# A change to a kernel

A Trainium2 kernel in raw Bass. Each change is traced through the code before it is run; then its result is given, and at the end why.

## The inputs

From the reference program:

~~~python
D_MODEL = 1024
BATCH = 1
SEQ = 512
DEPTH = 2
A_HEADS = 4
A_DK = 64
A_DV = 64
B_HEADS = 8
B_GROUPS = 2
B_HPG = B_HEADS // B_GROUPS
B_DH = 64
C_HEADS = 4
C_DH = 64
MIX_WIDTH = A_HEADS * A_DV + B_HEADS * B_DH + C_HEADS * C_DH
D_FF = 4 * D_MODEL
ROPE_THETA = 500000.0
ROT_DIM = B_DH // 4
EPS = 1e-6
NEG_BIG = -1e30
POS_BIG = 1e30
TINY = 1e-30
HGRN_CHUNK = 64
CMP_BLOCK = 32
CMP_STRIDE = 16
CMP_HIDDEN = 128
SEL_BLOCK = 64
SEL_TOPK = 16
WINDOW = 512
NSA_QBLOCK = 64
FOX_QBLOCK = 128
IN_SPLIT = (
    A_HEADS * A_DK, A_HEADS * A_DK, A_HEADS * A_DV, A_HEADS * A_DV,
    B_HEADS * B_DH,
    B_GROUPS * B_DH, B_GROUPS * B_DH,
    B_GROUPS * B_DH, B_GROUPS * B_DH,
    B_GROUPS * B_DH, B_GROUPS * B_DH,
    3 * B_HEADS,
    C_HEADS * C_DH, C_HEADS * C_DH, C_HEADS * C_DH, C_HEADS,
)
IN_WIDTH = sum(IN_SPLIT)
GRID_W = 64
Q_BLOCK = 128
A_HEAD_DIM = 64
A_ROT = A_HEAD_DIM // 4
A_Q = A_HEADS * 2 * A_HEAD_DIM
A_K = A_HEADS * 2 * A_HEAD_DIM
B_NOPE = 64
def setup_inputs(seed=0):
    out = dict(first_inputs(seed))
    for name, value in second_inputs(seed + 1).items():
        if name != "x":
            out[name + "_2"] = value
    return out
def setup_inputs(seed=0):
    import zlib
    import numpy as np
    out = dict(_drawn_inputs(seed))
    spreads = {}
    factors = {'hgrn_lb_logits': 2.873,
     'hgrn_onorm_g': 4.092,
     'nsa_qn_g': 8.0,
     'nsa_kn_g': 8.0,
     'nsa_cmp_pos': 5.445,
     'fox_qn_g': 5.579,
     'fox_kn_g': 6.067,
     'fox_fb': 27.41,
     'even_lam_q1_2': 7.242,
     'even_lam_k1_2': 8.0,
     'even_lam_q2_2': 8.0,
     'even_lam_k2_2': 6.391,
     'even_subln_g_2': 33.202,
     'even_q_norm_g_2': 8.0,
     'even_w_uq_2': 2.927,
     'even_kv_norm_g_2': 8.0,
     'odd_rel_bias_2': 43.86,
     'b_router_group_2': 6.918,
     'b_router_expert_2': 20.98}
    for name, (base, spread) in spreads.items():
        noise = np.random.default_rng([zlib.crc32(name.encode()), seed]).standard_normal(out[name].shape)
        drawn = base * np.exp(spread * noise) if base else spread * noise
        out[name] = jnp.asarray(drawn.astype(out[name].dtype))
    for name, factor in factors.items():
        out[name] = (out[name] * factor).astype(out[name].dtype)
    return out
~~~

## The kernel

This version passes the check below. Parts that the changes do not touch are left out, as marked.

~~~python
import math
from contextlib import ExitStack
import concourse.bass as bass
from concourse import mybir
F32 = mybir.dt.float32
F32R = mybir.dt.float32r
U32 = mybir.dt.uint32
ALU = mybir.AluOpType
ACT = mybir.ActivationFunctionType
AX = mybir.AxisListType
ADD, SUB, MUL, MAX, MIN = ALU.add, ALU.subtract, ALU.mult, ALU.max, ALU.min
NEG = -1e30
TINY = 1e-30
S, D = 512, 1024
# ... lines 15 to 19 left out
ALPHA = 4 ** 0.25
# ... lines 21 to 26 left out
NCONST = _o
# ... lines 28 to 58 left out
    tok = 2 * (128 * np.arange(4)[None, :, None] + p[:, None, None]) + np.arange(2)[None, None, :]
# ... lines 60 to 87 left out
    reciprocal = tensor_copy = memset = bn_stats = bn_aggr = max = max_index = tensor_single_scalar = _none
# ... lines 89 to 91 left out
        self.S, self.real, self.e, self.seen = S, real, Null(), {}
# ... lines 93 to 95 left out
    def wait_ge(self, name, *key):
        sig = self.S[name]
        if self.counting:
            return
        value = sig.at[key]
        if self.seen.get(name, 0) < value:
            self.seen[name] = value
            self.real.wait_ge(sig.h, value)
# ... lines 104 to 110 left out
    def then(self, name, inst, *key):
        key = key or ("step", self.S[name].n)
        inst.then_inc(*self.S[name](*key))
        self.wait_ge(name, *key)
# ... lines 115 to 121 left out
def bc(ap, axis, n):
    a = ap.unsqueeze(axis)
    sh = list(a.shape)
    sh[axis] = n
    return a.broadcast_to(sh)
# ... lines 127 to 131 left out
def mm(e, out, pairs, start=True, stop=True, skip=False):
# ... lines 133 to 136 left out
class Kern:
    def __init__(self, nc, ctx, A, out, scr):
        self.nc, self.A, self.out, self.xd, self.yd, self.tab = nc, A, out, scr["xd"], scr["yd"], scr["tab"]
        self.total = 52900
# ... lines 141 to 145 left out
        self.bank = [ctx.enter_context(nc.psum_tensor(f"ps{i}", [128, 512], F32)) for i in range(8)]
        self.osem = {n: ctx.enter_context(nc.semaphore("over_" + n)) for n in
                     ("idx", "w", "row", "gath", "turn", "xt", "up", "sig", "v", "down", "y", "out")}
        self.S = Sigs(nc, ctx)
        self.pe, self.dve, self.act = Eng(self.S, nc.tensor), Eng(self.S, nc.vector), Eng(self.S, nc.scalar)
        self.pool, self.sp = Eng(self.S, nc.gpsimd), Eng(self.S, nc.sync)
        self.top = self.pieces = 0
        self.layout()
    def m(self, off, n, parts=128, p0=0):
# ... lines 155 to 161 stand in the diff
        return self.rounded[off, n][:, :]
    def halves(self, off):
        return [self.r(off + 2048 * i, 2048).rearrange("p (k n) -> p k n", k=4) for i in range(2)]
    def block(self, off):
        hs = self.halves(off)
        return lambda kk: hs[kk // 4][:, kk % 4, :]
# ... lines 168 to 172 left out
    def layout(self):
        self.X = self.m(self.alloc(4096), 4096).rearrange("p (t n) -> p t n", t=4)
        self.HTo = self.alloc(4096)
        self.HT = self.m(self.HTo, 4096).rearrange("p (k n) -> p k n", k=8)
        self.slots = [self.alloc(4096) for _ in range(3)]
        self.spare = self.alloc(4096)
# ... lines 179 to 182 left out
        self.ident = const("ident")
# ... lines 184 to 196 left out
        A = self.A
        pairs = [(self.m(co, NCONST), A["c_main"])]
# ... lines 199 to 224 left out
        self.chunks, self.where, self.before, self.freed = weight_chunks(self.A), {}, {}, {}
# ... lines 226 to 252 left out
        sp = self.sp
# ... lines 254 to 273 left out
def dram_chunk(src, k, cols, parts=128):
    c0, n = cols
# ... lines 276 to 331 left out
        self.K, self.S, self.name, self.prev = K, K.S, name, prev.name if prev else None
# ... lines 333 to 348 left out
        K = self.K
# ... lines 350 to 358 left out
        K, S = self.K, self.S
# ... lines 360 to 369 left out
        K = self.K
# ... lines 371 to 376 left out
        K, S = self.K, self.S
# ... lines 378 to 398 left out
class Turn(Stage):
    def __init__(self, K, name, prev, lo, src=None, gain=None, scratch=0):
        self.lo, self.src, self.gain, self.scratch = lo, src, gain, scratch
        super().__init__(K, name, prev)
    def setup(self):
        K = self.K
# ... lines 405 to 416 left out
        K, S = self.K, self.S
# ... lines 418 to 432 left out
        K, S = self.K, self.S
# ... lines 434 to 453 left out
        def high(u):
            act.wait_ge("nx_gain", self.name, u)
            act.e.activation(self.place(self.hr, u), self.gained(u), ACT.Copy).then_inc(*S["nx_hi"](self.name, u))
# ... lines 457 to 462 left out
    def dve(self, dve):
        K, S = self.K, self.S
# ... lines 465 to 481 left out
        v.reciprocal(self.ss, self.ss).then_inc(*S["nx_norm"](self.name, "rec"))
# ... lines 483 to 489 left out
        def low(u):
            dve.wait_ge("nx_hi", self.name, u)
            v.tensor_tensor(self.place(self.lr, u), self.gained(u), self.place(self.hr, u).bitcast(F32),
                            SUB).then_inc(*S["nx_lo"](self.name, u))
# ... lines 494 to 498 left out
class Job:
    def __init__(self, mode, n, chunk, hi, lo, group, first=True, last=True, acts=None, dves=None):
        self.mode, self.n, self.chunk, self.hi, self.lo = mode, n, chunk, hi, lo
        self.group, self.first, self.last, self.acts, self.dves = group, first, last, acts, dves
class Dense(Stage):
    DEPTH = 4
    BANKS = ("dn_ev_a", "dn_ev_v")
    def __init__(self, K, name, prev, jobs, entered=None):
        self.jobs, self.entered = jobs, entered or (prev.name if prev else None)
        super().__init__(K, name, prev)
    def setup(self):
        K = self.K
# ... lines 511 to 513 left out
        for i, (job, kk) in enumerate(self.plan):
            if kk == 7:
                K.frees(job.chunk, "dn_lo", self.p0 + i)
    def piece(self, i):
        K = self.K
        job, kk = self.plan[i]
# ... lines 520 to 522 left out
    def acc(self, job, j):
        return self.K.bank[4 * (job.group % 2) + j]
    def pe(self, pe):
        S = self.S
        pe.wait_end(self.entered)
        for i, (job, kk) in enumerate(self.plan):
            pe.wait_ge("dn_lo", self.p0 + i)
            if kk == 0 and job.first and job.group >= 2:
                for j in range(4):
                    pe.wait_any(self.BANKS, self.name, job.group - 2, j)
            _, wh, wl = self.piece(i)
            self.ready(pe, job, kk)
            xh, xl = job.hi(kk), job.lo(kk)
# ... lines 536 to 542 stand in the diff
            r.then_inc(*S["dn_mm"](self.p0 + i))
            self.pe_beside(pe, i)
    def act(self, act):
        for i in range(3):
            self.high(act, i)
        act.wait_end(self.entered)
        for i, (job, kk) in enumerate(self.plan):
# ... lines 550 to 556 left out
    def high(self, act, i):
        job, kk = self.plan[i]
        w, wh, _ = self.piece(i)
        self.K.wait_weights(act, job.chunk)
        if self.p0 + i >= 4:
            act.wait_ge("dn_mm", self.p0 + i - 4)
        act.e.activation(wh, w, ACT.Copy).then_inc(*self.S["dn_hi"](self.p0 + i))
# ... lines 564 to 567 left out
        for i, (job, kk) in enumerate(self.plan):
# ... lines 569 to 575 left out
    def low(self, dve, i):
        w, wh, wl = self.piece(i)
        dve.wait_ge("dn_hi", self.p0 + i)
        dve.e.tensor_tensor(wl, w, wh.bitcast(F32), SUB).then_inc(*self.S["dn_lo"](self.p0 + i))
# ... lines 580 to 588 left out
        K = self.K
        K.load_weights(K.names.index(self.jobs[-1].chunk))
def copies(dst, view=lambda ps: ps):
    def acts(act, st, job, j, ps):
        if j % 2 == 0:
            act.e.activation(dst(j), view(ps), ACT.Copy).then_inc(*st.S["dn_ev_a"](st.name, job.group, j))
# ... lines 595 to 598 left out
def adds(K, n, alpha=None):
    def dves(dve, st, job, j, ps):
        x = K.X[:, j, 512 * n:512 * n + 512]
        if alpha is None:
            r = dve.e.tensor_tensor(x, x, ps, ADD)
        else:
            r = dve.e.scalar_tensor_tensor(x, x, alpha, ps, MUL, ADD)
        r.then_inc(*st.S["dn_ev_v"](st.name, job.group, j))
    return {"dves": dves}
def head_norm(K, act, dve, name, key, x, n, d, gain, sq, ss):
    S, e = K.S, (act or dve).e
# ... lines 610 to 636 left out
        base = K.L0
        self.l = l
        self.PJ = K.m(base, 4 * 2588).rearrange("p (t n) -> p t n", t=4)
        self.MIXo = base + 4 * 2588
        self.MIX = K.m(self.MIXo, 4096).rearrange("p (t n) -> p t n", t=4)
# ... lines 642 to 647 left out
        self.F = F
        hi, lo = K.block(K.HTo), K.block(F.MIXo)
        jobs = []
        for g, c0 in enumerate(PROJ):
# ... lines 652 to 661 left out
        F, S = self.F, self.S
# ... lines 663 to 670 left out
        F, K, v, jj = self.F, self.K, dve.e, j - 2
# ... lines 672 to 687 left out
        K, F = self.K, self.F
# ... lines 689 to 693 left out
        for g, c0 in enumerate(PROJ):
# ... lines 695 to 707 left out
        K, units, going = self.K, self.units(), []
# ... lines 709 to 733 left out
        self.K, self.F, self.S, self.sid = K, F, K.S, ("np", F.l)
# ... lines 735 to 745 left out
        self.hr = K.m(H0 + 1104, 256).rearrange("p (g i n) -> p g i n", g=2, i=4)
# ... lines 747 to 753 left out
        K, S, l = self.K, self.S, self.F.l
# ... lines 755 to 760 left out
        K, F, S, l = self.K, self.F, self.S, self.F.l
# ... lines 762 to 820 left out
        K, F, S, l = self.K, self.F, self.S, self.F.l
# ... lines 822 to 847 left out
        K, F, S, l, v = self.K, self.F, self.S, self.F.l, dve.e
# ... lines 849 to 913 left out
        self.F, self.N = F, N
        super().__init__(K, name, prev)
    def setup(self):
        K, F = self.K, self.F
        M, W = F.MIXo, F.W
        self.pairs = ((F.T1, F.Kt), tuple(K.m(M + 1024 * i, 1024).rearrange("p (j n) -> p j n", j=2) for i in range(2)))
# ... lines 920 to 927 left out
        K, F, S, sid = self.K, self.F, self.S, self.name
# ... lines 929 to 976 left out
        F, S, sid = self.F, self.S, self.name
# ... lines 978 to 995 left out
        K = self.K
# ... lines 997 to 1000 left out
        F, S, sid, v = self.F, self.S, self.name, dve.e
# ... lines 1002 to 1018 left out
        K, F, S, sid, v = self.K, self.F, self.S, self.name, dve.e
# ... lines 1020 to 1066 left out
class Unit:
    def __init__(self, q, k, nk, mask, v, dv, group, col, first, last, ready=None):
        self.q, self.k, self.nk, self.mask, self.v, self.dv = q, k, nk, mask, v, dv
        self.group, self.col, self.first, self.last, self.ready = group, col, first, last, ready
class Attention(Stage):
    SB, TB, OB = (0, 1, 2), (3, 4), (5, 6, 7)
    def rings(self, off):
        K = self.K
        self.Sb, self.Eb, self.Tb, self.Mb = (
            [K.m(off + 512 * i, 512) for i in r] for r in (range(3), range(3, 7), range(7, 10), range(10, 12)))
    SIZE = 12 * 512
# ... lines 1078 to 1082 left out
    def out(self, g):
        return self.K.bank[self.OB[g % len(self.OB)]]
# ... lines 1085 to 1088 left out
    def dve_first(self, dve):
        pass
    def bias(self, dve, u):
        return self.units[u].mask
    def finish(self, dve, g):
        pass
    def pe_step(self, pe, u):
        pass
    def act_step(self, act, u):
        pass
    def pe(self, pe):
        K, S, sid = self.K, self.S, self.name
# ... lines 1101 to 1124 left out
    def act(self, act):
        K, S, sid = self.K, self.S, self.name
        act.wait_end(self.prev)
        self.act_first(act)
        for ph, u in lagged(len(self.units), 0, 2):
            w = self.units[u]
            if ph == 0:
# ... lines 1132 to 1136 left out
                act.e.activation(self.Eb[u % 4][:, 0:w.nk], src[:, 0:w.nk], ACT.Exp, bias=self.negm(u),
                                 scale=-1.0 if w.mask is not None else 1.0,
# ... lines 1139 to 1145 left out
    def dve(self, dve):
        K, S, sid, v = self.K, self.S, self.name, dve.e
        dve.wait_end(self.prev)
        self.dve_first(dve)
        for ph, u in lagged(len(self.units), 0, 2, 6):
            w = self.units[u]
            if ph == 0:
                s = K.bank[self.SB[u % 3]][:, 0:w.nk]
                if w.mask is not None:
                    m = self.bias(dve, u)
                    dve.wait_ge("at_qk", sid, u)
# ... lines 1157 to 1160 left out
                else:
                    dve.wait_ge("at_qk", sid, u)
                    r = v.tensor_reduce(self.negm(u), s, AX.X, MAX, negate=True)
                r.then_inc(*S["at_max"](sid, u))
# ... lines 1165 to 1175 left out
class Pair:
    def __init__(self, terms, nk, mask, v, group, col, end):
        self.terms, self.nk, self.mask, self.v, self.group, self.col, self.end = terms, nk, mask, v, group, col, end
def three(qh, ql, kh, kl):
    return (qh, kh), (ql, kh), (qh, kl)
class Pairs(Stage):
    RINGS = 14 * 512
    def rings(self, off, scores=0, turned=4, exps=8):
        K = self.K
# ... lines 1185 to 1194 left out
    def turn_bank(self, h):
        return self.K.bank[4 + h]
    def out(self, g):
        return self.K.bank[6 + g % 2]
    def pe_first(self, pe):
        pass
    def act_first(self, act):
# ... lines 1202 to 1207 stand in the diff
        return self.pairs[p].mask[h]
    def weight(self, dve, p):
        r = self.sums(p)
        dve.then("pa_w", dve.e.reciprocal(r, r))
    def pe(self, pe):
        K, S, sid = self.K, self.S, self.name
        pe.wait_end(self.prev)
        self.pe_first(pe)
        opened = set()
# ... lines 1217 to 1222 stand in the diff
                for i in range(3):
                    for h in range(2):
                        q, k = w.terms[h][i]
                        r = pe.e.matmul(self.score_bank(p, h)[:, 0:w.nk], q, k, start=i == 0, stop=i == 2)
                        if i == 2:
                            r.then_inc(*S["pa_qk"](sid, p, h))
# ... lines 1229 to 1240 stand in the diff
                        pe.wait_ge("pa_lo", sid, w.group - 2)
                    first = not self.pe_group(pe, w.group)
                    opened.add(w.group)
                else:
                    first = False
                pe.wait_ge("pa_ea", sid, p)
                pe.wait_ge("pa_ev", sid, p)
# ... lines 1248 to 1254 left out
    def act(self, act):
        K, S, sid = self.K, self.S, self.name
        act.wait_end(self.prev)
        self.act_first(act)
        for ph, p in lagged(len(self.pairs), 0, 2, 4):
            w = self.pairs[p]
            if ph == 0:
                for h in range(2):
                    act.wait_ge("pa_max", sid, p, h)
                    if p >= 3:
                        act.wait_ge("pa_turn", sid, p - 3, h)
                    act.e.activation(self.Eb[p % 3][h][:, 0:w.nk], self.Sb[p % 2][h][:, 0:w.nk], ACT.Exp,
                                     bias=self.negm(p, h), scale=-1.0,
                                     accum_out=self.sums(p, h)).then_inc(*S["pa_exp"](sid, p, h))
            elif ph == 1:
                act.wait_ge("pa_turn", sid, p, 0)
                if p >= 2:
# ... lines 1272 to 1277 stand in the diff
    def dve(self, dve):
        K, S, sid, v = self.K, self.S, self.name, dve.e
        dve.wait_end(self.prev)
        self.dve_first(dve)
        for ph, p in lagged(len(self.pairs), 0, 1, 2, 4):
            w = self.pairs[p]
            if ph == 0:
                for h in range(2):
# ... lines 1286 to 1289 left out
                    v.tensor_tensor_reduce(self.Sb[p % 2][h][:, 0:w.nk], self.score_bank(p, h)[:, 0:w.nk],
                                           m[:, 0:w.nk], -1.0, 3e38, ADD, MIN,
                                           self.negm(p, h)).then_inc(*S["pa_max"](sid, p, h))
# ... lines 1293 to 1298 left out
            elif ph == 2:
                dve.wait_ge("pa_turn", sid, p, 1)
                if p >= 2:
# ... lines 1302 to 1311 stand in the diff
        super().__init__(K, name, prev)
    def setup(self):
        K, F, N = self.K, self.F, self.N
        self.rings(F.W)
        self.SUM = K.m(K.HTo + 3072 + 256, 128)
# ... lines 1317 to 1319 left out
        self.hr, self.lr = K.halves(K.HTo), K.halves(F.MIXo)
        self.pairs = []
        for i in range(4):
            for t in range(4):
                for kind in range(2):
                    nk, c = 128 * (t + 1), slice(128 * t, 128 * t + 128)
                    terms = []
                    for g in range(2):
                        rows = slice(64 * g, 64 * g + 64)
                        terms.append(three(N.QH[rows, i, c], N.QL[rows, i, c], N.KH[rows, kind, 0:nk],
                                           N.KL[rows, kind, 0:nk]))
                    mask = K.cmask[:, 384 - 128 * t:512]
                    vc = (1408, 1664)[kind]
                    self.pairs.append(Pair(terms, nk, (mask, mask),
                                           lambda g, j, vc=vc: F.PJ[:, j, vc + 64 * g:vc + 64 * g + 64], i, 128 * t,
                                           t == 3 and kind == 1))
# ... lines 1336 to 1342 stand in the diff
        K, S, sid, N = self.K, self.S, self.name, self.N
        for t in range(4):
            for h in range(4):
                for gg in range(2):
                    rows, c = slice(64 * gg, 64 * gg + 64), slice(128 * t, 128 * t + 128)
# ... lines 1348 to 1363 left out
    def pe_group(self, pe, i):
        rows = slice(32 * i, 32 * i + 32)
# ... lines 1366 to 1371 left out
    def act_first(self, act):
        K, S, sid = self.K, self.S, self.name
        for b in range(2):
            act.wait_ge("ac_p", sid, "hgrn", b)
            act.e.activation(self.hr[0][:, b, :], K.bank[6 + b][:, :], ACT.Copy).then_inc(*S["ac_a"](sid, "hgrn", b))
        act.wait_ge("ac_v", sid, "sub")
        act.e.activation(self.ce()[:, :, :, 0:31], self.ce()[:, :, :, 0:31], ACT.Exp).then_inc(*S["ac_a"](sid, "exp"))
        for gg in range(2):
            act.wait_ge("ac_p", sid, "turn", gg)
            act.e.activation(self.PT[:, gg], K.bank[2 + gg][:, :].rearrange("p (t n) -> p t n", t=4),
                             ACT.Copy).then_inc(*S["ac_a"](sid, "turn", gg))
    def dve_first(self, dve):
        K, S, sid, v, mx = self.K, self.S, self.name, dve.e, self.mx
        c = self.ce()[:, :, :, 0:31]
        dve.then("ac_v", v.memset(self.CE, 0.0))
        dve.wait_ge("ac_p", sid, "qk")
        for gg in range(2):
            ps = K.bank[gg][:, :].rearrange("p (t h n) -> p t h n", t=4, h=4)
            for t in range(4):
                r = v.tensor_tensor(c[:, t, 4 * gg:4 * gg + 4, :], ps[:, t, :, 0:31], bc(K.cmadd[:, t, 0:31], 1, 4), ADD)
        dve.then("ac_v", r)
        dve.then("ac_v", v.tensor_reduce(mx, c, AX.X, MAX))
        v.tensor_tensor(c, c, bc(mx, 3, 31), SUB).then_inc(*S["ac_v"](sid, "sub"))
        for b in range(2):
            dve.wait_ge("ac_a", sid, "hgrn", b)
            v.tensor_tensor(self.lr[0][:, b, :], K.bank[6 + b][:, :], self.hr[0][:, b, :].bitcast(F32),
                            SUB).then_inc(*S["ac_v"](sid, "hgrn", b))
        dve.wait_ge("ac_a", sid, "exp")
        for t in range(4):
            r = v.tensor_tensor(c[:, t], c[:, t], bc(K.cmmul[:, t, 0:31], 1, 8), MUL)
        dve.then("ac_v", r)
        dve.then("ac_v", v.tensor_reduce(mx, c, AX.X, ADD))
        dve.then("ac_v", v.tensor_scalar(mx, mx, TINY, None, MAX))
        dve.then("ac_v", v.reciprocal(mx, mx))
        dve.then("ac_v", v.tensor_tensor(mx, mx, self.N.gs[:, :, 0:8], MUL))
        v.tensor_tensor(c, c, bc(mx, 3, 31), MUL).then_inc(*S["ac_v"](sid, "p"))
# ... lines 1408 to 1412 left out
class Fox(Pairs):
    def __init__(self, K, name, prev, F):
        self.F = F
        super().__init__(K, name, prev)
    def setup(self):
        K, F = self.K, self.F
# ... lines 1419 to 1426 left out
        self.SUM = K.m(z0 + 48, 32)
        self.Mb = [K.m(K.L0 + 2588 * (1 + i) + 512, 512) for i in range(2)]
        self.hr, self.lr = K.halves(K.HTo), K.halves(F.MIXo)
        self.pairs = []
        for hp in range(2):
            for t in range(4):
                nk, c = 128 * (t + 1), slice(128 * t, 128 * t + 128)
                rows = [slice(64 * h, 64 * h + 64) for h in range(2)]
                terms = [three(self.QH[r, hp, c], self.QL[r, hp, c], self.KH[r, hp, 0:nk], self.KL[r, hp, 0:nk])
                         for r in rows]
                vc = 2328 + 128 * hp
                self.pairs.append(Pair(terms, nk, None, lambda h, j, vc=vc: F.PJ[:, j, vc + 64 * h:vc + 64 * h + 64],
                                       hp, 128 * t, t == 3))
# ... lines 1440 to 1446 stand in the diff
        for t in range(4):
            for i in range(4):
                r = pe.e.transpose(K.bank[t][:, 128 * i:128 * i + 128], F.PJ[:, t, 1816 + 128 * i:1944 + 128 * i], K.ident)
# ... lines 1450 to 1465 left out
        pe.wait_ge("fx_v", sid, "kl", 3)
        pe.wait_ge("fx_v", sid, "cq")
        pe.wait_ge("fx_a", sid, "nc", 3)
    def act_first(self, act):
        K, S, sid = self.K, self.S, self.name
# ... lines 1471 to 1474 left out
        for t in range(4):
            act.wait_ge("fx_p", sid, "turn", t)
            ps, c = K.bank[t][:, :].rearrange("p (i n) -> p i n", i=4), slice(128 * t, 128 * t + 128)
            act.e.activation(self.QH[:, :, c], ps[:, 0:2, :], ACT.Copy, scale=0.125).then_inc(*S["fx_a"](sid, "q", t))
            act.e.activation(self.KH[:, :, c], ps[:, 2:4, :], ACT.Copy).then_inc(*S["fx_a"](sid, "k", t))
        for h in range(4):
            act.wait_ge("fx_p", sid, "nc", h)
            act.e.activation(self.NC[:, h, :], K.bank[5 + h % 2][:, :], ACT.Copy, scale=-1.0).then_inc(*S["fx_a"](sid, "nc", h))
    def dve_first(self, dve):
        K, F, S, sid, v = self.K, self.F, self.S, self.name, dve.e
        z, lf = self.z, self.lf
        dve.then("fx_v", v.tensor_tensor(z.rearrange("p (t h) -> p t h", t=4), F.PJ[:, :, 2584:2588],
                                         bc(K.g[F.l]["fb"], 1, 4), ADD))
        dve.then("fx_v", v.tensor_scalar(lf, z, -1.0, None, MUL))
        v.tensor_tensor(lf, lf, z, MIN).then_inc(*S["fx_v"](sid, "min"))
        dve.wait_ge("fx_a", sid, "exp")
        v.tensor_scalar(lf, lf, 1.0, None, ADD).then_inc(*S["fx_v"](sid, "one"))
        dve.then("fx_v", v.tensor_scalar(z, z, 0.0, None, MIN))
        dve.wait_ge("fx_a", sid, "ln")
        dve.then("fx_v", v.tensor_tensor(lf, z, lf, SUB), sid, "lf")
        lv = lf.rearrange("p (t h) -> p t h", t=4)
        for h in range(4):
            if h >= 2:
                dve.wait_ge("fx_p", sid, "nc", h - 2)
            v.tensor_copy(self.wide[h % 2].rearrange("p (t n) -> p t n", t=4),
                          bc(lv[:, :, h], 2, 128)).then_inc(*S["fx_v"](sid, "wide", h))
        for t in range(4):
            ps, c = K.bank[t][:, :].rearrange("p (i n) -> p i n", i=4), slice(128 * t, 128 * t + 128)
            dve.wait_ge("fx_a", sid, "k", t)
            v.scalar_tensor_tensor(self.QL[:, :, c], ps[:, 0:2, :], 0.125, self.QH[:, :, c].bitcast(F32), MUL,
                                   SUB).then_inc(*S["fx_v"](sid, "ql", t))
            v.tensor_tensor(self.KL[:, :, c], ps[:, 2:4, :], self.KH[:, :, c].bitcast(F32),
                            SUB).then_inc(*S["fx_v"](sid, "kl", t))
        dve.wait_ge("fx_p", sid, "cq")
        dve.then("fx_v", v.tensor_copy(self.cq, K.bank[4][:, 0:16]), sid, "cq")
        dve.wait_ge("fx_a", sid, "nc", 3)
    def bias(self, dve, p, i):
        (hp, t), nk = divmod(p, 4), self.pairs[p].nk
        m, h = self.Mb[i], 2 * hp + i
        if p:
            dve.wait_ge("pa_max", self.name, p - 1, i)
        dve.then("fx_m", dve.e.scalar_tensor_tensor(m[:, 0:nk], self.NC[:, h, 0:nk], self.cq[:, 4 * t + h:4 * t + h + 1],
                                                    self.K.cmask[:, 384 - 128 * t:512], ADD, ADD), self.name, p, i)
        return m
class Ffn(Dense):
    def __init__(self, K, name, prev, l, hlo):
        self.l = l
        base = K.L0
# ... lines 1523 to 1525 left out
        hi, lo = K.block(K.HTo), K.block(hlo)
        jobs, g = [], 0
# ... lines 1528 to 1542 left out
        S, i = self.S, 16 * job.half + 4 * job.c + j
# ... lines 1544 to 1553 left out
    def relu_v(self, dve, st, job, j, ps):
        S, i, v = self.S, 16 * job.half + 4 * job.c + j, dve.e
# ... lines 1556 to 1560 left out
        for i in range(i - 3, i + 1):
            dve.wait_ge("ff_hi", self.name, i)
            v.tensor_tensor(self.al[i % 16], self.R2[i % 4], self.ah[i % 16].bitcast(F32),
                            SUB).then_inc(*S["ff_lo"](self.name, i))
# ... lines 1565 to 1567 left out
class Norm(Stage):
    def __init__(self, K, name, prev, gains):
        self.gains = gains
        super().__init__(K, name, prev)
    def act(self, act):
        K, S, sid = self.K, self.S, self.name
# ... lines 1574 to 1577 left out
        for t in range(4):
            act.e.activation(K.X[:, t, :], K.X[:, t, :], ACT.Identity, bias=nb[:, t:t + 1],
                             scale=self.stats()[1][:, t, 1:2]).then_inc(*S["ln_a"](sid, t))
    def stats(self):
        K = self.K
        return (K.small[:, 64:112].rearrange("p (t k n) -> p t k n", t=4, k=2),
                K.small[:, 112:120].rearrange("p (t n) -> p t n", t=4))
    def dve(self, dve):
        K, S, sid, v = self.K, self.S, self.name, dve.e
# ... lines 1587 to 1602 left out
        dve.wait_ge("d_ln", self.gains.names)
# ... lines 1604 to 1611 left out
        self.K, self.l, self.names = K, l, (names, l)
        self.gb, self.bb = K.m(off, 1024), K.m(off + 1024, 1024)
    def load(self, sp):
        for b, n in ((self.gb, "_g_2"), (self.bb, "_b_2")):
            sp.e.dma_start(b, self.K.A[self.names[0] + n][self.l].partition_broadcast(128)).then_inc(
                *self.K.S["d_ln"](self.names))
# ... lines 1618 to 1624 stand in the diff
            sp.wait_end(self.prev)
            self.loads.load(sp)
        super().sp(sp)
class Even:
    def __init__(self, K):
        o, H = K.L0, K.HTo
        self.QKV = K.m(o, 6144).rearrange("p (t n) -> p t n", t=4)
        self.LC = K.m(o + 6144, 1664).rearrange("p (t n) -> p t n", t=4)
        self.lo = o + 7808
        self.MIX = K.m(o + 7808, 4096).rearrange("p (t n) -> p t n", t=4)
        self.ro = o + 11904
        w0 = self.ro + Attention.SIZE
# ... lines 1637 to 1644 left out
        self.SUM = K.m(H + 1416, 64)
# ... lines 1646 to 1656 left out
class Diff(Attention):
# ... lines 1658 to 1670 left out
    def maps(self, u, m):
        t, h = divmod(u, 4)
        rows = slice(64 * m, 64 * m + 64)
# ... lines 1674 to 1699 left out
    def dve_first(self, dve):
        K, M, S, v = self.K, self.M, self.S, dve.e
        lam_init = 0.8 - 0.6 * math.exp(-0.3 * 0)
        pv = M.lam4.rearrange("p (a b) n -> p a b n", a=2)
        dve.wait_ge("d_even", "even")
        dve.then("df_v", v.tensor_tensor(pv[:, :, 0, :], pv[:, :, 0, :], pv[:, :, 1, :], MUL))
        v.tensor_reduce(M.lam[:, 0:2], pv[:, :, 0, :], AX.X, ADD).then_inc(*S["df_v"]("dots"))
        for t in range(4):
            rope(dve, "df_v", M.QKV[:, t, 0:1024].rearrange("p (n d) -> p n d", n=16), 16, 8, K.rope[:, t, :], M.sc,
                 "rope", t)
        dve.wait_ge("df_lam", "exp")
        dve.then("df_v", v.tensor_tensor(M.lam[:, 2:3], M.lam[:, 1:2], M.lam[:, 0:1], SUB))
        dve.then("df_v", v.tensor_scalar(M.lam[:, 2:3], M.lam[:, 2:3], -lam_init, None, ADD))
        dve.then("df_v", v.tensor_scalar(M.sg, M.sg, 1.0 - lam_init, None, MUL))
# ... lines 1714 to 1873 left out
class Mla(Attention):
# ... lines 1875 to 1877 left out
    def setup(self):
# ... lines 1879 to 1882 left out
        for t in range(4):
            for i in range(4):
                c0 = 128 * (4 * hg + i) + 64
                self.units.append(Unit(M.QT2[:, i, 128 * t:128 * t + 128], M.KT2[:, i, :], 512, None,
                                       lambda j, c0=c0: M.UKV[:, j, c0:c0 + 64], 64, t, 64 * i, i == 0, i == 3))
    def pe_first(self, pe):
        K, M, S, sid, hg = self.K, self.M, self.S, self.name, self.hg
        for t in range(4):
            pe.wait_ge("ml_v", sid, "kf", t)
            for q in range(2):
                if t >= 2:
                    pe.wait_ge("ml_a", sid, t - 2, q)
                for i in range(4):
                    src = M.UQ[:, t, 384 * hg + 96 * i:384 * hg + 96 * i + 96] if q == 0 else M.kf[:, 96 * i:96 * i + 96]
# ... lines 1897 to 1899 left out
    def act_first(self, act):
        K, M, S, sid = self.K, self.M, self.S, self.name
        for t in range(4):
            for q in range(2):
                act.wait_ge("ml_p", sid, t, q)
                act.e.activation((M.QT2, M.KT2)[q][:, :, 128 * t:128 * t + 128],
                                 K.bank[2 * (t % 2) + q][0:96, :].rearrange("p (i n) -> p i n", i=4), ACT.Copy,
                                 scale=(96.0 ** -0.5, 1.0)[q]).then_inc(*S["ml_a"](sid, t, q))
    def dve_first(self, dve):
        M, S, sid, hg, v = self.M, self.S, self.name, self.hg, dve.e
        kv = M.kf.rearrange("p (h d) -> p h d", h=4)
        for t in range(4):
            uk = M.UKV[:, t, 512 * hg:512 * hg + 512].rearrange("p (h d) -> p h d", h=4)
            if t:
                dve.wait_ge("ml_p", sid, t - 1, 1)
            v.tensor_copy(kv[:, :, 0:64], uk[:, :, 0:64]).then_inc(*S["ml_v"](sid, "kn", t))
            v.tensor_copy(kv[:, :, 64:96], bc(M.LC[:, t, 384:416], 1, 4)).then_inc(*S["ml_v"](sid, "kf", t))
    def finish(self, dve, t):
        v, c0 = dve.e, 512 + 256 * self.hg
        r = self.SUM[:, 4 * t:4 * t + 4]
        dve.then("at_f", v.reciprocal(r, r))
# ... lines 1921 to 1995 stand in the diff
        super().__init__(K, name, prev)
    def setup(self):
# ... lines 1998 to 2243 left out
    def act_turned(self, act, e):
        for half in range(2):
            act.wait_ge("ex_turn", self.l, e, half)
            act.e.activation(self.XH[e % 2][:, 4 * half:4 * half + 4, :], self.turned(half),
                             ACT.Copy).then_inc(*self.S["ex_xh"](self.l, e, half))
# ... lines 2249 to 2287 left out
    def dve_turned(self, dve, e):
        for half in range(2):
            k = slice(4 * half, 4 * half + 4)
            dve.wait_ge("ex_xh", self.l, e, half)
            dve.e.tensor_tensor(self.XL[e % 2][:, k, :], self.turned(half), self.XH[e % 2][:, k, :].bitcast(F32),
                                SUB).then_inc(*self.S["ex_xl"](self.l, e, half))
# ... lines 2294 to 2413 left out
class Combine(Stage):
# ... lines 2415 to 2425 left out
    def act(self, act):
        K, l = self.K, self.l
        for t in range(4):
            act.e.activation(K.X[:, t, :], K.X[:, t, :], ACT.Copy, scale=ALPHA).then_inc(*self.S["cb_a"](l, t))
# ... lines 2430 to 2444 left out
def stages(K):
    todo = []
    def add(cls, name, *args, **kw):
        todo.append(cls(K, name, todo[-1] if todo else None, *args, **kw))
        return todo[-1]
    base = K.L0
    add(Setup, "setup")
    for l in range(2):
        F = First(K, l)
        add(Turn, f"norm1_{l}", F.MIXo, gain=K.g[l]["g1"], scratch=F.W)
        add(Proj, f"proj_{l}", F)
        N = NsaPrep(K, F)
# ... lines 2457 to 2463 stand in the diff
    for l in range(2):
        if l == 0:
            M = Even(K)
            add(Turn, "even_x", M.lo, src=lambda t: K.X[:, t, :])
            hi, lo = K.block(K.HTo), K.block(M.lo)
            add(Dense, "even_proj", [
                Job("tok", 512 if c < 3 else 416, ("even", c), hi, lo, c,
                    **copies(lambda j, c=c: M.QKV[:, j, 512 * c:512 * c + 512] if c < 3 else M.LC[:, j, :]))
                for c in range(4)])
            add(Diff, "diff", M)
# ... lines 2474 to 2480 stand in the diff
            qkv = K.m(base, 12288).rearrange("p (t n) -> p t n", t=4)
# ... lines 2482 to 2492 stand in the diff
        E = add(Experts, f"experts_{l}", l, R)
        add(Overflow, f"overflow_{l}", l, R, E)
        gains = Gains(K, l, "ln2", base + 8192)
        add(Combine, f"combine_{l}", l, R, gains)
# ... lines 2497 to 2513 left out
def kernel(**inputs):
# ... lines 2515 to 2525 left out
    for c in range(64):
        c0 = min(max(c - 8, 0), 48)
# ... lines 2528 to 2530 left out
    for n, a in data.items():
        arrays[f"in_{n}"] = a
        A[n] = nc.dram_tensor(f"in_{n}", a.shape, mybir.dt.from_np(a.dtype), kind="ExternalInput").ap()
# ... lines 2534 to 2540 left out
~~~

## The check

Each version is built for the chip and then run in the instruction-level simulator with its race detector on. The run must end, and the outputs must be finite and agree with the reference within bounds. A version can fail by a data race, a semaphore race, a deadlock, NaN or inf, wrong values, a read of memory that it has not written, or a refusal by the build. The simulator fills memory that was never written with NaN and refuses most reads of bytes that still belong to an earlier tile.

## Change 1, to the kernel above

~~~diff
--- before.py
+++ after.py
@@ -155,7 +155,7 @@
         assert off + n <= self.total, (off, n)
         return self.mem[p0:p0 + parts, off:off + n]
     def r(self, off, n):
-        assert off + n <= self.total and n <= 4096, (off, n)
+        assert off + n <= self.total, (off, n)
         if (off, n) not in self.rounded:
             self.rounded[off, n] = self.nc.alloc_sbuf_tensor_at(f"r{off}_{n}", [128, n], F32R,
                                                                 offset=self.at + 4 * off)
@@ -536,7 +536,8 @@
             for j in range(4):
                 c = slice(128 * j, 128 * j + 128)
                 if job.mode == "tok":
-                    o, pairs = self.acc(job, j)[:, 0:job.n], ((xh[:, c], wh), (xh[:, c], wl), (xl[:, c], wh))
+                    rest = xl(j) if callable(xl) else xl[:, c]
+                    o, pairs = self.acc(job, j)[:, 0:job.n], ((xh[:, c], wh), (xh[:, c], wl), (rest, wh))
                 else:
                     o, pairs = self.acc(job, j)[:, :], ((wh[:, c], xh), (wh[:, c], xl), (wl[:, c], xh))
                 r = mm(pe.e, o, pairs, job.first and kk == 0, job.last and kk == 7)
@@ -1202,6 +1203,17 @@
         pass
     def dve_first(self, dve):
         pass
+    def pe_scores_ready(self, pe, p):
+        pass
+    def pe_turn_bank_free(self, pe, p, h):
+        if p:
+            pe.wait_ge("pa_ev" if h else "pa_ea", self.name, p - 1)
+    def pe_turned(self, pe, p):
+        pass
+    def act_turned(self, act, p):
+        pass
+    def dve_turned(self, dve, p):
+        pass
     def pe_group(self, pe, g):
         return False
     def bias(self, dve, p, h):
@@ -1217,6 +1229,7 @@
         for ph, p in lagged(len(self.pairs), 0, 2, 3):
             w = self.pairs[p]
             if ph == 0:
+                self.pe_scores_ready(pe, p)
                 for h in range(2):
                     if p >= 2:
                         pe.wait_ge("pa_max", sid, p - 2, h)
@@ -1229,12 +1242,12 @@
             elif ph == 1:
                 for h in range(2):
                     pe.wait_ge("pa_norm", sid, p, h)
-                    if p:
-                        pe.wait_ge("pa_ev" if h else "pa_ea", sid, p - 1)
+                    self.pe_turn_bank_free(pe, p, h)
                     for j in range(w.nk // 128):
                         c = slice(128 * j, 128 * j + 128)
                         r = pe.e.transpose(self.turn_bank(h)[:, c], self.Eb[p % 3][h][:, c], K.ident)
                     r.then_inc(*S["pa_turn"](sid, p, h))
+                self.pe_turned(pe, p)
             else:
                 if w.group not in opened:
                     if w.group >= 2:
@@ -1272,6 +1285,7 @@
                     act.wait_ge("pa_pv", sid, p - 2)
                 act.e.activation(self.Tb[p % 2][0][:, 0:w.nk], self.turn_bank(0)[:, 0:w.nk],
                                  ACT.Copy).then_inc(*S["pa_ea"](sid, p))
+                self.act_turned(act, p)
             elif w.end:
                 act.wait_ge("pa_pv", sid, p)
                 act.e.activation(self.high(w.group), self.out(w.group)[:, :], ACT.Copy).then_inc(*S["pa_hi"](sid, w.group))
@@ -1302,10 +1316,12 @@
                     dve.wait_ge("pa_pv", sid, p - 2)
                 v.tensor_copy(self.Tb[p % 2][1][:, 0:w.nk],
                               self.turn_bank(1)[:, 0:w.nk]).then_inc(*S["pa_ev"](sid, p))
+                self.dve_turned(dve, p)
             elif w.end:
                 dve.wait_ge("pa_hi", sid, w.group)
-                v.tensor_tensor(self.low(w.group), self.out(w.group)[:, :], self.high(w.group).bitcast(F32),
-                                SUB).then_inc(*S["pa_lo"](sid, w.group))
+                blocks = [a.rearrange("p (t n) -> p t n", t=4)
+                          for a in (self.out(w.group)[:, :], self.high(w.group).bitcast(F32))]
+                v.tensor_tensor(self.low(w.group), *blocks, SUB).then_inc(*S["pa_lo"](sid, w.group))
 class Nsa(Pairs):
     def __init__(self, K, name, prev, F, N, H):
         self.F, self.N, self.H = F, N, H
@@ -1336,7 +1352,7 @@
     def high(self, g):
         return self.hr[(2 + g) // 4][:, (2 + g) % 4, :]
     def low(self, g):
-        return self.lr[(2 + g) // 4][:, (2 + g) % 4, :]
+        return self.lr[(2 + g) // 4][:, (2 + g) % 4, :].rearrange("p (t n) -> p t n", t=4)
     def ce(self):
         return self.CE.rearrange("p (t h n) -> p t h n", t=4, h=8)
     def pe_first(self, pe):
@@ -1440,7 +1456,7 @@
     def high(self, g):
         return self.hr[1][:, 2 + g, :]
     def low(self, g):
-        return self.lr[1][:, 2 + g, :]
+        return self.lr[1][:, 2 + g, :].rearrange("p (t n) -> p t n", t=4)
     def pe_first(self, pe):
         K, F, S, sid = self.K, self.F, self.S, self.name
         lv = self.lf.rearrange("p (t h) -> p t h", t=4)
@@ -1618,7 +1634,7 @@
 class Out(Dense):
     def __init__(self, K, name, prev, chunk, lo, alpha=None, gains=None):
         self.loads = gains
-        jobs = [Job("tok", 512, (*chunk, n), K.block(K.HTo), K.block(lo), n, **adds(K, n, alpha)) for n in range(2)]
+        jobs = [Job("tok", 512, (*chunk, n), K.block(K.HTo), lo, n, **adds(K, n, alpha)) for n in range(2)]
         super().__init__(K, name, prev, jobs)
     def sp(self, sp):
         if self.loads:
@@ -1921,75 +1937,97 @@
         dve.then("at_fin", v.tensor_tensor(self.M.MIX[:, t, c0:c0 + 256].rearrange("p (h d) -> p h d", h=4),
                                            self.out(t)[:, 0:256].rearrange("p (h d) -> p h d", h=4), bc(r, 2, 64), MUL),
                  self.name, t)
-class Odd(Attention):
+class Odd(Pairs):
     def setup(self):
         K = self.K
         o = K.L0
         self.QKV = K.m(o, 12288).rearrange("p (t n) -> p t n", t=4)
         self.rings(o + 12288)
-        w0 = o + 12288 + self.SIZE
-        self.TBs = [K.m(w0 + 896 * i, 896) for i in range(2)]
-        self.QK = [K.m(K.HTo + 1024 * i, 1024) for i in range(3)]
-        self.SUM = K.m(K.HTo + 3072, 128)
-        self.units = []
-        for h in range(16):
-            hp, hh = divmod(h, 2)
-            rows, qb = slice(64 * hh, 64 * hh + 64), self.QK[hp % 3]
+        w0 = o + 12288 + self.RINGS
+        self.tables = [K.m(w0 + 896 * i, 896) for i in range(4)]
+        self.SUM = K.m(w0 + 3584, 128)
+        self.QK = [[K.r(K.spare + 2048 * i + 512 * j, 512) for j in range(4)] for i in range(2)]
+        self.hr = K.halves(K.HTo)
+        whole = K.r(o, 12288).rearrange("p (t n) -> p t n", t=4)
+        self.lows = [whole[:, :, 128 * g:128 * g + 128] for g in range(8)]
+        self.pairs = []
+        for hp in range(8):
+            qh, ql, kh, kl = self.QK[hp % 2]
             for t in range(4):
-                s0 = 64 * (6 - 2 * t)
-                self.units.append(Unit(qb[rows, 128 * t:128 * t + 128], qb[rows, 512:1024], 512,
-                                       self.TBs[h % 2][:, s0:s0 + 512],
-                                       lambda j, h=h: self.QKV[:, j, 2048 + 64 * h:2112 + 64 * h], 64, h, 64 * t,
-                                       t == 0, t == 3))
-    OB = (5, 6)
+                c, s0 = slice(128 * t, 128 * t + 128), 64 * (6 - 2 * t)
+                rows = [slice(64 * h, 64 * h + 64) for h in range(2)]
+                self.pairs.append(Pair([three(qh[r, c], ql[r, c], kh[r, :], kl[r, :]) for r in rows], 512,
+                                       [self.table(hp, h)[:, s0:s0 + 512] for h in range(2)],
+                                       lambda h, j, c0=2048 + 128 * hp: self.QKV[:, j, c0 + 64 * h:c0 + 64 * h + 64],
+                                       hp, 128 * t, t == 3))
+    def table(self, hp, h):
+        return self.tables[2 * (hp % 2) + h]
+    def high(self, g):
+        return self.hr[g // 4][:, g % 4, :]
+    def low(self, g):
+        return self.lows[g]
+    def lo(self, kk):
+        return lambda j: self.lows[kk][:, j, :]
     def sp(self, sp):
         rel = self.K.A["rel"]
         sp.wait_end(self.prev)
         for h in range(16):
-            if h >= 2:
-                sp.wait_ge("at_max", self.name, 4 * (h - 2) + 3)
-            tb, s = self.TBs[h % 2], self.S[f"d_rel{h % 2}"]
+            hp, i = divmod(h, 2)
+            if hp >= 2:
+                sp.wait_ge("pa_max", self.name, 4 * (hp - 2) + 3, i)
+            tb, s = self.table(hp, i), self.S[f"d_rel{h % 4}"]
             sp.e.dma_start(tb[0:64, :], rel[h, :, 1:15, :].rearrange("c j n -> c (j n)")).then_inc(*s(h))
             sp.e.dma_start(tb[64:128, :], rel[h, :, 0:14, :].rearrange("c j n -> c (j n)")).then_inc(*s(h))
-    def turn_heads(self, pe, k):
-        K, S, sid, (hp, q) = self.K, self.S, self.name, divmod(k, 2)
-        if k >= 1:
-            pe.wait_ge("od_a", sid, k - 1)
-        for t in range(4):
-            c = 1024 * q + 128 * hp
-            r = pe.e.transpose(K.bank[7][:, 128 * t:128 * t + 128], self.QKV[:, t, c:c + 128], K.ident)
-        r.then_inc(*S["od_p"](sid, k))
-    def evacuate_heads(self, act, k):
-        K, S, sid, (hp, q) = self.K, self.S, self.name, divmod(k, 2)
-        if hp >= 3:
-            act.wait_ge("at_qk", sid, 8 * (hp - 3) + 7)
-        act.wait_ge("od_p", sid, k)
-        act.e.activation(self.QK[hp % 3][:, 512 * q:512 * q + 512], K.bank[7][:, :], ACT.Copy,
-                         scale=(0.125, 1.0)[q]).then_inc(*S["od_a"](sid, k))
+    def pe_heads(self, pe, hp):
+        K, S, sid = self.K, self.S, self.name
+        for q in range(2):
+            if hp:
+                pe.wait_ge("od_v", sid, hp - 1, q)
+            for t in range(4):
+                c = 1024 * q + 128 * hp
+                r = pe.e.transpose(self.turn_bank(q)[:, 128 * t:128 * t + 128], self.QKV[:, t, c:c + 128], K.ident)
+            r.then_inc(*S["od_p"](sid, hp, q))
+    def act_heads(self, act, hp):
+        for q in range(2):
+            act.wait_ge("od_p", self.name, hp, q)
+            act.e.activation(self.QK[hp % 2][2 * q], self.turn_bank(q)[:, :], ACT.Copy,
+                             scale=(0.125, 1.0)[q]).then_inc(*self.S["od_a"](self.name, hp, q))
+    def dve_heads(self, dve, hp):
+        for q in range(2):
+            dve.wait_ge("od_a", self.name, hp, q)
+            hi, lo = self.QK[hp % 2][2 * q:2 * q + 2]
+            dve.e.scalar_tensor_tensor(lo, self.turn_bank(q)[:, :], (0.125, 1.0)[q], hi.bitcast(F32), MUL,
+                                       SUB).then_inc(*self.S["od_v"](self.name, hp, q))
     def pe_first(self, pe):
-        self.turn_heads(pe, 0)
-        self.turn_heads(pe, 1)
+        self.pe_heads(pe, 0)
+        self.pe_heads(pe, 1)
     def act_first(self, act):
-        self.evacuate_heads(act, 0)
-        self.evacuate_heads(act, 1)
-    def pe_step(self, pe, u):
-        if u % 8 == 0:
-            pe.wait_ge("od_a", self.name, u // 4 + 1)
-        if u % 4 == 0 and u < 56:
-            self.turn_heads(pe, u // 4 + 2)
-    def act_step(self, act, u):
-        if u % 4 == 2 and u < 56:
-            self.evacuate_heads(act, u // 4 + 2)
-    def bias(self, dve, u):
-        dve.wait_ge(f"d_rel{u // 4 % 2}", u // 4)
-        return self.units[u].mask
-    def finish(self, dve, h):
-        v = dve.e
-        r = self.SUM[:, 4 * h:4 * h + 4]
-        dve.then("at_f", v.reciprocal(r, r))
-        dve.then("at_fin", v.tensor_tensor(self.QKV[:, :, 64 * h:64 * h + 64],
-                                           self.out(h)[:, 0:256].rearrange("p (t d) -> p t d", t=4), bc(r, 2, 64), MUL),
-                 self.name, h)
+        self.act_heads(act, 0)
+        self.act_heads(act, 1)
+    def dve_first(self, dve):
+        self.dve_heads(dve, 0)
+        self.dve_heads(dve, 1)
+    def pe_scores_ready(self, pe, p):
+        if p % 4 == 0:
+            pe.wait_ge("od_v", self.name, p // 4, 1)
+    def pe_turn_bank_free(self, pe, p, h):
+        super().pe_turn_bank_free(pe, p, h)
+        pe.wait_ge("od_v", self.name, max(1, min(7, p // 4 + 1)), h)
+    def pe_turned(self, pe, p):
+        if p % 4 == 3 and p < 24:
+            pe.wait_ge("pa_ea", self.name, p)
+            pe.wait_ge("pa_ev", self.name, p)
+            self.pe_heads(pe, p // 4 + 2)
+    def act_turned(self, act, p):
+        if p % 4 == 3 and p < 24:
+            self.act_heads(act, p // 4 + 2)
+    def dve_turned(self, dve, p):
+        if p % 4 == 3 and p < 24:
+            self.dve_heads(dve, p // 4 + 2)
+    def bias(self, dve, p, i):
+        h = 2 * (p // 4) + i
+        dve.wait_ge(f"d_rel{h % 4}", h)
+        return self.pairs[p].mask[i]
 class Router(Stage):
     def __init__(self, K, name, prev, l, ln):
         self.l, self.ln = l, ln.name
@@ -2457,7 +2495,7 @@
         H = add(Hgrn, f"hgrn_{l}", F, N)
         add(Nsa, f"nsa_{l}", F, N, H)
         add(Fox, f"fox_{l}", F)
-        add(Out, f"out_{l}", ("o", l), F.MIXo)
+        add(Out, f"out_{l}", ("o", l), K.block(F.MIXo))
         hlo = base + 16384
         add(Turn, f"norm2_{l}", hlo, gain=K.g[l]["g2"], scratch=hlo + 4096)
         add(Ffn, f"ffn_{l}", l, hlo)
@@ -2474,7 +2512,8 @@
             add(MlaProj, "mla_proj", M)
             for hg in range(2):
                 add(Mla, f"mla_{hg}", M, hg)
-            mixed, lo, chunk = lambda t: M.MIX[:, t, :], base, ("even_o",)
+            add(Turn, "mix2_0", base, src=lambda t: M.MIX[:, t, :])
+            lo_of, chunk = K.block(base), ("even_o",)
         else:
             lo = base + 12288
             add(Turn, "odd_x", lo, src=lambda t: K.X[:, t, :])
@@ -2482,11 +2521,9 @@
             add(Dense, "odd_proj", [
                 Job("tok", 512, ("odd", c), K.block(K.HTo), K.block(lo), c,
                     **copies(lambda j, c=c: qkv[:, j, 512 * c:512 * c + 512])) for c in range(6)])
-            add(Odd, "odd")
-            mixed, chunk = lambda t: qkv[:, t, 0:1024], ("odd_o",)
+            lo_of, chunk = add(Odd, "odd").lo, ("odd_o",)
         gains = Gains(K, l, "ln1", base + 22300)
-        add(Turn, f"mix2_{l}", lo, src=mixed)
-        add(Out, f"out2_{l}", chunk, lo, alpha=ALPHA, gains=gains)
+        add(Out, f"out2_{l}", chunk, lo_of, alpha=ALPHA, gains=gains)
         ln = add(Norm, f"ln1_{l}", gains)
         add(Turn, f"route_x_{l}", None, src=lambda t: K.X[:, t, :])
         R = add(Router, f"router_{l}", l, ln)
~~~

### Trace

**Step 1. Hunks in order.**
- `r`: the `n <= 4096` limit goes; only the `total` bound stays.
- `Dense.pe`: `rest = xl(j) if callable(xl) else xl[:, c]` in "tok" mode.
- `Pairs`: five hooks added; `pe_turn_bank_free` holds the old `pa_ea`/`pa_ev` wait.
- `Pairs.dve`: the low write becomes [128, 4, 128].
- `Nsa.low`, `Fox.low`: views rearranged to match.
- `Out`: takes a `lo` function instead of an offset.
- `Odd`: becomes a `Pairs`. QK high/low go in `K.spare`, highs in `K.HTo`, lows over the q columns of QKV; four tables; semaphores `od_p`, `od_a`, `od_v`, `d_rel0..3`; banks 4 and 5 are shared by head turns and weight turns.
- `stages`: `mix2_1` is removed, `mix2_0` stays, callers of `Out` are adapted.

**Step 2. Space.** `RINGS` is 14*512 = 7168. Tables start at o+19456 and end at o+23040; `SUM` ends at o+23168. `Gains` at base+22300 needs 2048 and already ended at base+24348, so the top does not grow. The r view over o..o+12288 lies below that. QK: 2 × 4 × 512 = 4096, exactly the size allocated for `spare`.

**Step 3. Gains over tables.** Gains words 22300..24348 cover part of table 3 (22144..23040) and `SUM`. Could the load come early? `Out.sp` does `sp.wait_end(self.prev)` first, and `prev` is now Odd itself. The load follows Odd's end.

**Step 4. SUM count.** 8 head pairs × 4 t = 32 pairs. Nsa has 4*4*2 = 32 pairs with `SUM` of 128; Fox has 8 with 32. Four words a pair fits 128.

**Step 5. Operand layout.** QK[i] is qh, ql, kh, kl; `act_heads` writes `2 * q` (0 and 2), and `dve_heads` takes `[2q:2q+2]`, writing index 1 or 3. The unpacking agrees. High is round(s·ps), low is s·ps − high with the same s, 0.125 or 1.0. `scalar_tensor_tensor` has one PSUM input, which VectorE allows; the output is in SBUF. Rows 0–63 and 64–127 serve the two heads. Table slices start at 384, 256, 128, 0, and 384+512 = 896 fits.

**Step 6. First trips.** PE runs `pe_heads(0)` into banks 4 and 5, then for hp 1 waits `od_v` (0,0). ACT needs only `od_p` (0,0), DVE only `od_a` (0,0), so this moves. Pair 0 waits `od_v` (0,1); DVE executes in order, so (0,0) is also done, and its wait on `od_a` puts the highs before it. Turn of pair 0 waits `od_v` at max(1, min(7, 1)) = 1 for its own bank: heads 1 are fully read before the bank is overwritten.

**Step 7. A refill, p = 3.** PE turns pair 3, then waits `pa_ea` 3 and `pa_ev` 3 before `pe_heads(2)`. Can these waits form a circle? `pa_ea` 3 needs `pa_turn` (3,0) and `pa_pv` 1; pair 1's product is at lag 3, step 4, before turn 3 at step 5. `pa_ev` 3 is at DVE step 5, whose `pa_max` 5 needs score 5 and whose norm 4 needs exp 4 from ACT step 4. Score 5 shares PE step 5; `lagged` is left out, but with phases in listed order it precedes the turn, and in reverse order DVE also reaches `ev` 3 before `max` 5. Then ACT waits `od_p` (2,0), DVE `od_a` (2,0). None depends on later PE work.

**Step 8. Banks 4 and 5 at refill.** Bank 4's reader is ACT (`pa_ea` 3), bank 5's is DVE (`pa_ev` 3); both are waited for. Turn 4 then waits `od_v` of 4//4+1 = 2, the heads just placed there. Middle: p = 15 places heads 5, turn 16 waits 5. Last: p = 23 places heads 7, turn 24 waits 7; pairs 28–31 clamp 8 to 7. While DVE reads bank 4 for q = 0, ACT reads bank 5; different banks do not collide.

**Step 9. QK reuse.** Heads 2 overwrite QK[0], read by scores 0..3. `od_p` (2,0) comes after those matmuls on PE, and the Trainium skill's TensorE page states that matmuls complete in program order. DVE's old read of high is covered too: `pe_heads(1)` waited `od_v` (0,q). Pair 8 waits `od_v` (2,1), produced around step 5. Heads 3 come after turn 7, past all scores of pairs 4..7.

**Step 10. Spare against Out.** `Dense.act` runs `self.high` three times before `act.wait_end`, and the removed Turn stood between. If the pieces lie in spare (their placement is left out), does a high overwrite a live QK? ACT's last Odd trip is `pa_pv` 31 before its final copy, so all scores are complete. DVE's last trip waits `pa_hi` 7, after that. At entry, Odd's ACT and DVE wait the end of odd_proj. Other users of spare are not printed.

**Step 11. Lows over QKV.** `lows[g]` covers columns 128g..128g+127 of each t block of 3072. The only reader is the q turn of `pe_heads(g)`, finished before group g's scores; V starts at 2048. Writing waits `pa_hi` g, itself after `pa_pv`. Out reads `lows[kk][:, j, :]`, 128 by 128, matching token block j; the high slice `xh[:, c]` holds the same tokens. PE enters after Odd's end. The written tensor is F32R, as are the other rounded operands.

**Step 12. Output groups.** Eight groups alternate banks 6 and 7; group g waits `pa_lo` g−2, and PE completes in order. `pe_group` returns False, so `first` is True once per group. The lines placing the flag are left out; Fox, with the same group shape, uses this path.

**Step 13. Tables.** Head h uses table 2*(hp%2)+i = h % 4 and `d_rel{h % 4}`. Before load h+4, SP waits `pa_max` of the last pair using head h; that reader already waited its `d_rel`. Later increments cannot satisfy an earlier wait. The three further names (`od_v`, `d_rel2`, `d_rel3`) rest on `Sigs`, which is left out.

**Step 14. Remaining callers.** Nsa and Fox write the same bytes with a split view; source and target are all [128,4,128]. First's Out passes `K.block(F.MIXo)`, and `mix2_0` writes base, which `K.block(base)` reads.

**Step 15. Weighing.** No printed line gives a fault. The riskiest access is the reuse of banks 4 and 5 between head and weight turns, closed by `pa_ea`/`pa_ev` before `pe_heads` and the `od_v` wait in `pe_turn_bank_free`. What remains is unseen use of spare and the 12288-word rounded view. The forecast is a pass.

Verdict before the run: it passes the check (chance of passing: 75 in 100).

### Result

The version passed the check. It also gave the right result on a Trainium2 chip.

## Why change 1 passed

A near version read memory that it had not written, or went out of bounds:

~~~text
RuntimeError: Attempt to read data for sbuf tensor r28088_1024_120 (id: 79) accessed memory that's potentially conflicting with
  - r28088_12288_124 (line 160, 
~~~

From that version to this one:

~~~diff
--- before.py
+++ after.py
@@ -1949,5 +1949,4 @@
         self.QK = [[K.r(K.spare + 2048 * i + 512 * j, 512) for j in range(4)] for i in range(2)]
         self.hr = K.halves(K.HTo)
-        self.rest = [K.r(o + 3072 * t, 1024) for t in range(4)]
         whole = K.r(o, 12288).rearrange("p (t n) -> p t n", t=4)
         self.lows = [whole[:, :, 128 * g:128 * g + 128] for g in range(8)]
@@ -1969,5 +1968,5 @@
         return self.lows[g]
     def lo(self, kk):
-        return lambda j: self.rest[j][:, 128 * kk:128 * kk + 128]
+        return lambda j: self.lows[kk][:, j, :]
     def sp(self, sp):
         rel = self.K.A["rel"]
~~~

The change could most easily have broken where Out reads the low parts that Odd leaves over the dead q columns. `low` writes `self.lows[g]`, a slice of `whole = K.r(o, 12288)`. `lo` reads `self.lows[kk][:, j, :]`, a slice of the same tensor.

The near version read the same bytes through `self.rest`, made by `K.r(o + 3072 * t, 1024)`. `r` keys on `(off, n)`, so that was a separate allocation over the same words. Its run stopped: a read of `r28088_1024_120` was "potentially conflicting with" `r28088_12288_124`. The names give one offset, 28088, and lengths 1024 and 12288: `rest[0]` against `whole`. The message, as far as it is printed, names no instruction; the reader is likely Out's low-term matmul.

The message says only that the read is "potentially conflicting" with the overlapping tensor. Taken with the lines that differ, the rule is that a read through one allocated tensor is in most cases refused when its bytes were last written through another that overlaps it. `lo` reading `self.lows` keeps one tensor for writing and reading. The 12288-word view also needs the relaxed `assert off + n <= self.total`.

The order holds by other lines: the q turn is done before group g's scores, `low` waits `pa_hi`, and Out's PE enters after Odd ends. For banks 4 and 5, `pa_ea`/`pa_ev` before `pe_heads` and `od_v` in `pe_turn_bank_free` keep head and weight turns apart.

The trace in hindsight. The forecast was right. Steps 6 to 9 decided the ordering, and their trip numbers recount: p = 3, 15 and 23 place heads 2, 5 and 7, and pairs 28 to 31 clamp to 7.

Step 11 checked bytes, columns and order, but did not ask whether writer and reader use one allocated tensor, which is what the near version broke. Step 15 only listed "the 12288-word rounded view" as open.

Steps 7, 10, 12 and 13 leaned on left-out lines: `lagged`, the placement of the pieces, the flag for `first`, and `Sigs`. The result settles these for this version, and the reported chip run gave the right values too. How the near version would behave on a chip is not run.

To carry over. When a change stores a result over a larger buffer through a tensor allocated at a fixed offset, check that each reader slices that same allocation: here an overlapping allocation with another length was refused, though the bytes were the same.
